# A change to a kernel

A Trainium2 kernel in raw Bass. Each change is traced through the code before it is run; then its result is given, and at the end why.

## The inputs

From the reference program:

~~~python
D_MODEL = 1024
BATCH = 1
SEQ = 512
DEPTH = 1
DEC_BATCH = 8
DEC_SEQ = 1
PAST_LEN = 2048
PAGE_SIZE = 128
SSD_EXPAND = 2
D_SSD = SSD_EXPAND * D_MODEL
SSD_HEAD_DIM = 64
SSD_HEADS = D_SSD // SSD_HEAD_DIM
SSD_GROUPS = 4
SSD_STATE = 128
CONV_WIDTH = 4
SSD_CHUNK = 128
D_XBC = D_SSD + 2 * SSD_GROUPS * SSD_STATE
ATT_HEAD_DIM = 64
ATT_SLOTS = 8
ATT_GROUPS = ((128, 1), (512, 4), (2048, 16))
N_ATT_GROUPS = 3
ATT_HEADS = ATT_SLOTS * N_ATT_GROUPS
D_ATT_QK = ATT_HEADS * ATT_HEAD_DIM
D_ATT = ATT_SLOTS * ATT_HEAD_DIM
ATT_SCALE = ATT_HEAD_DIM ** -0.5
ROPE_THETA = 10000.0
EPS = 1e-6
N_IN = D_SSD + D_XBC + SSD_HEADS + 3 * D_ATT_QK + D_ATT + 2 * D_MODEL
kernel_name = 'ssd_dilated_swa_gated_hybrid_step'
F32 = jnp.float32
_drawn_inputs = setup_inputs
def setup_inputs(seed: int = 0) -> dict:
    key = jax.random.key(seed)
    ks = jax.random.split(key, 24)
    nrm = jax.random.normal
    win_rows = [min(w, PAST_LEN) for (w, _) in ATT_GROUPS]
    dt0 = jnp.exp(jax.random.uniform(ks[0], (DEPTH, SSD_HEADS)) * (np.log(0.1) - np.log(0.001)) + np.log(0.001))
    return {
        'x_prompt': nrm(ks[1], (BATCH, SEQ, D_MODEL), F32),
        'x_sample': nrm(ks[2], (DEC_BATCH, DEC_SEQ, D_MODEL), F32),
        'state_conv': nrm(ks[3], (DEPTH, DEC_BATCH, CONV_WIDTH - 1, D_XBC), F32),
        'state_ssm': 0.1 * nrm(ks[4], (DEPTH, DEC_BATCH, SSD_HEADS, SSD_HEAD_DIM, SSD_STATE), F32),
        'cache_kv_w128': nrm(ks[5], (DEPTH, DEC_BATCH, win_rows[0], 2, ATT_SLOTS, ATT_HEAD_DIM), F32),
        'cache_kv_w512': nrm(ks[6], (DEPTH, DEC_BATCH, win_rows[1], 2, ATT_SLOTS, ATT_HEAD_DIM), F32),
        'cache_kv_w2048': nrm(ks[7], (DEPTH, DEC_BATCH, win_rows[2], 2, ATT_SLOTS, ATT_HEAD_DIM), F32),
        'norm_w': 1.0 + 0.02 * nrm(ks[8], (DEPTH, D_MODEL), F32),
        'w_in': nrm(ks[9], (DEPTH, D_MODEL, N_IN), F32) * D_MODEL ** -0.5,
        'conv_w': nrm(ks[10], (DEPTH, CONV_WIDTH, D_XBC), F32) * CONV_WIDTH ** -0.5,
        'conv_b': 0.01 * nrm(ks[11], (DEPTH, D_XBC), F32),
        'dt_bias': dt0 + jnp.log(-jnp.expm1(-dt0)),
        'a_log': jnp.log(jax.random.uniform(ks[12], (DEPTH, SSD_HEADS), F32, 1.0, 16.0)),
        'd_skip': 1.0 + 0.1 * nrm(ks[13], (DEPTH, SSD_HEADS), F32),
        'ssd_norm_w': 1.0 + 0.02 * nrm(ks[14], (DEPTH, D_SSD), F32),
        'q_norm_w': 1.0 + 0.02 * nrm(ks[15], (DEPTH, ATT_HEAD_DIM), F32),
        'k_norm_w': 1.0 + 0.02 * nrm(ks[16], (DEPTH, ATT_HEAD_DIM), F32),
        'w_ssd_br': nrm(ks[17], (DEPTH, D_SSD, D_MODEL), F32) * D_SSD ** -0.5,
        'w_att_br': nrm(ks[18], (DEPTH, D_ATT, D_MODEL), F32) * D_ATT ** -0.5,
        'w_out': nrm(ks[19], (DEPTH, D_MODEL, D_MODEL), F32) * D_MODEL ** -0.5,
    }
def setup_inputs(seed=0):
    import zlib
    import numpy as np
    out = dict(_drawn_inputs(seed))
    spreads = {}
    factors = {'conv_b': 3.33, 'ssd_norm_w': 5.87, 'q_norm_w': 8.0, 'k_norm_w': 3.327}
    for name, (base, spread) in spreads.items():
        noise = np.random.default_rng([zlib.crc32(name.encode()), seed]).standard_normal(out[name].shape)
        drawn = base * np.exp(spread * noise) if base else spread * noise
        out[name] = __import__('jax').numpy.asarray(drawn.astype(out[name].dtype))
    for name, factor in factors.items():
        out[name] = (out[name] * factor).astype(out[name].dtype)
    return out
~~~

## The kernel

This version passes the check below. Parts that the changes do not touch are left out, as marked.

~~~python
from contextlib import ExitStack
import numpy as np
import concourse.bass as bass
from concourse import mybir
F32 = mybir.dt.float32
F32R = mybir.dt.float32r
ALU = mybir.AluOpType
ACT = mybir.ActivationFunctionType
AX = mybir.AxisListType
P = 128
D = 1024
T = 512
B = 8
R = B + T
HALF = R // 2
KD = D // P
SLOT = 2048
NT = T // P
DSSD, GROUPS, NSTATE, HEADS = 2048, 4, 128, 32
DXBC = DSSD + 2 * GROUPS * NSTATE
UNITS = DSSD // P
PER_GROUP = UNITS // GROUPS
SLOTS, HD, NG = 8, 64, 3
DATT = SLOTS * HD
HP = SLOTS // 2
WINDOWS = (128, 512, 2048)
DILATIONS = (1, 4, 16)
EPS = 1e-6
EXP_LN = 6
SCALE = HD ** -0.5
TAPS = 4
XU = DXBC // P
S0 = TAPS - 1 + T
BUF = S0 + TAPS * B
CONV = BUF - (TAPS - 1)
CS = T + TAPS - 1
TAIL = (TAPS - 1) * (1 + B)
RING = 7
NKEYS = P
_SIZES = [DSSD, DXBC, HEADS, NG * DATT, NG * DATT, NG * DATT, DATT, D, D]
OFF = dict(zip(["z", "xbc", "dt", "q", "k", "v", "za", "gs", "ga"], np.cumsum([0] + _SIZES[:-1]).tolist()))
OFF_X, OFF_B, OFF_C = OFF["xbc"], OFF["xbc"] + DSSD, OFF["xbc"] + DSSD + GROUPS * NSTATE
# ... lines 43 to 55 left out
ITEMS = weight_items()
ITEM_AT = {it: i for i, it in enumerate(ITEMS)}
POOL_SPLITS = ()
BESIDE_HEADS = {1: {0: 7}, 2: {0: 7, 1: 5}}
SPREAD_FIRST = 5
SLOTS_S = 4
SHAPES = {"rm": (4, 512), "dt": (KD, P), "bs": (UNITS, P), "ba": (4, 512)}
def item_units(i):
    return tuple(range({"rm": 0, "dt": 1, "bs": 1, "ba": 4}.get(ITEMS[i][0], 2)))
def plan():
    out = [("squares",), ("split", 0), ("init",)]
    def proj(*item, unit=None):
        i = ITEM_AT[item]
        if i + 1 < len(ITEMS) and not unit and ("split", i + 1) not in out:
            out.append(("split", i + 1))
        units = item_units(i) if unit is None else (unit,)
        out.append(("proj", i, units))
        return ("use", i, units)
    za_uses = []
    def whole(*item):
        out.append(proj(*item))
# ... lines 77 to 103 left out
    def tiles(item, unit):
        use = proj(*item, unit=unit)
        _, i, units = out.pop()
        return [("proj", i, units, k) for k in range(KD)], use
    def pieces():
        for item, unit in ((("za", 1), 1), (("dt", 0), 0), (("bc", 0), 0)):
            ks, use = tiles(item, unit)
            for k in ks:
                out.append(k)
                if k is ks[-1] and item[0] == "za":
                    out.append(use)
                yield use
# ... lines 116 to 176 left out
    def visit(count):
        for step in visits[:count]:
            if step[1] and step[1] % PER_GROUP == 0:
                out.append(("sgroup", step[1] // PER_GROUP))
            out.append(step)
        del visits[:count]
# ... lines 183 to 187 left out
        for half in range(2):
# ... lines 189 to 205 left out
PLAN = plan()
PW_NORM, PW_CONV = 0, KD
PW_CONVB = PW_CONV + XU * TAPS
PW_SNORM = PW_CONVB + XU
PW_D = PW_SNORM + UNITS
PW_DTB, PW_ALOG = PW_D + UNITS, PW_D + UNITS + 1
PW_QW = PW_ALOG + 1
PW_KW = PW_QW + HD
NPARAM = PW_KW + HD
C_ID, C_CAUSAL, C_PREV, C_STRIDED, C_TRI = 0, P, 2 * P, 3 * P, 4 * P
C_PLACE = 5 * P
RT = 2 * NT + 1
C_COS = C_PLACE + 2 * SLOTS * B - B
C_SIN = C_COS + RT * HD // 2
NCONST = C_SIN + RT * HD // 2
class Bank:
    def __init__(self, tile, filled, freed):
        self.tile, self.filled, self.freed = tile, filled, freed
        self.uses, self.frees = {}, 0
    def take(self, pe, key):
        assert key not in self.uses, key
        if self.frees:
            pe.wait_ge(self.freed, self.frees)
        self.uses[key] = len(self.uses) + 1
        self.frees += 1
    def full(self, eng, key):
        eng.wait_ge(self.filled, self.uses[key])
class Chain:
    def __init__(self, eng, sem):
        self.eng, self.sem, self.n = eng, sem, 0
    def link(self, ins):
        self.n += 1
        ins.then_inc(self.sem, 1)
        self.eng.wait_ge(self.sem, self.n)
class Arena:
    def __init__(self, nc, base, end):
        self.nc, self.at, self.end = nc, base, end
    def tile(self, name, shape, dt=F32):
        t = self.nc.alloc_sbuf_tensor_at(name, shape, dt, offset=self.at)
        self.at += (int(np.prod(shape[1:])) * 4 + 31) // 32 * 32
        assert self.at <= self.end, (name, self.at, self.end)
        return t
def hybrid_kernel(nc, xT, wpack, params, consts, sel_in, state_conv, ssm_in, caches,
                  y_out, tail_out, ssmp_out, kvp_out, ssms_out, kvs_out):
    ctx = ExitStack()
    with ctx:
        def sem(name):
            return ctx.enter_context(nc.semaphore(name))
        def sb(name, shape, dt=F32):
            return ctx.enter_context(nc.sbuf_tensor(name, shape, dt))
# ... lines 256 to 258 left out
        raw = sb("w_raw", [P, 2, SLOT])
        wH = sb("wH", [P, 2, SLOT], F32R)
        wL = sb("wL", [P, 2, SLOT], F32R)
# ... lines 262 to 273 left out
        qS = a0.tile("qS", [B, 3, NG, T])
        oU = a0.tile("oU", [P, NG, HP, T])
        mst = a0.tile("mst", [P, NG, NT, SLOTS])
        lst = a0.tile("lst", [P, NG, NT, SLOTS])
        a1 = Arena(nc, a0.at, end)
        st = a1.tile("st", [P, 2, NT, T])
        qT = a1.tile("qT", [P, HP, T])
        kT = a1.tile("kT", [P, HP, T])
        vv = a1.tile("vv", [P, NT, T])
        ropeA = a1.tile("ropeA", [P, 2, RT, HD])
        ropeB = a1.tile("ropeB", [P, 2, RT, HD])
        pt_at = a1.at
        sq = a1.tile("sq", [P, 2, T])
        ss = a1.tile("ss", [P, 2, SLOTS])
        rst = a1.tile("rst", [P, 2, SLOTS])
        qn = a1.tile("qn", [P, T])
        t1 = a1.tile("t1", [P, T])
        t2 = a1.tile("t2", [P, T])
        Sx = a1.tile("Sx", [P, 2, 2 * NT - 1, P])
        PT = Arena(nc, pt_at, end).tile("PT", [P, 2, 2 * NT - 1, P])
        l2 = a1.tile("l2", [P, 2, NT - 1])
        mx2 = a1.tile("mx2", [P, 2, NT - 1])
        nm = a1.tile("nm", [P, 2, NT])
        ai = Arena(nc, a0.at, end)
        xw = ai.tile("xw", [P, KD, R])
        xsq = ai.tile("xsq", [P, KD, R])
        rs = ai.tile("rs", [P, R])
        a2 = Arena(nc, a0.at, end)
        sel = a2.tile("sel", [SLOTS, HP, P])
        selR = a2.tile("selR", [SLOTS, HP, P], F32R)
        mH_ = a2.tile("mH_", [SLOTS, NG, T], F32R)
        mT = a2.tile("mT", [SLOTS, NG, T])
        lT = a2.tile("lT", [SLOTS, NG, T])
        mL_ = nc.alloc_sbuf_tensor_at("mL_", [SLOTS, NG, T], F32R, offset=a2.at - 4 * NG * T)
        mm_ = a2.tile("mm_", [SLOTS, T])
        den = a2.tile("den", [SLOTS, T])
        dtmp = a2.tile("dtmp", [SLOTS, T])
        mtmp = a2.tile("mtmp", [P, T])
        ring = a2.tile("ring", [P, RING, T])
        KT = a2.tile("KT", [P, 2, HP, NKEYS])
        qd = a2.tile("qd", [P, NG * HP * B, 2])
        sS = a2.tile("sS", [P, NG, SLOTS, B])
        pself = a2.tile("pself", [B, NG, T])
        sself = a2.tile("sself", [B, NG, SLOTS])
        pS = a2.tile("pS", [SLOTS * B, NG * NKEYS + NG])
        Ms = a2.tile("Ms", [SLOTS * B, 1])
        nMs = a2.tile("nMs", [SLOTS * B, 1])
        ls = a2.tile("ls", [SLOTS * B, 1])
        pTs = a2.tile("pTs", [P, NG, SLOTS, B])
        pB = a2.tile("pB", [B, SLOTS, NG])
        SD = a2.tile("SD", [B, NG, SLOTS, B])
        gta = a2.tile("gta", [P, R])
        zg = a2.tile("zg", [P, HP, R])
        a3 = Arena(nc, base, end)
        ygn = a3.tile("ygn", [P, UNITS, R])
        ceil_ = a3.at
        XS = a3.tile("XS", [P, UNITS, B])
        ZS = a3.tile("ZS", [P, UNITS, B])
        BCS = a3.tile("BCS", [P, 2, GROUPS, B])
        dsb = a3.tile("dsb", [P, UNITS, 2 * B])
        gS = a3.tile("gS", [P, KD, R])
        Eb = nc.alloc_sbuf_tensor_at("Eb", [P, 2, 2, T], F32, offset=a3.at - 4 * 6 * R)
        kept_ = a3.at
        stc = a3.tile("stc", [P, XU, B, TAPS - 1])
        tail = a3.tile("tail", [P, XU, TAIL])
        buf = a3.tile("buf", [P, 2, BUF])
        cacc = a3.tile("cacc", [P, CONV])
        cth = a3.tile("cth", [P, CONV])
        wcv = a3.tile("wcv", [P, XU, TAPS + 1])
        BT = a3.tile("BT", [P, CONV])
        CT = a3.tile("CT", [P, CONV])
        xu = a3.tile("xu", [P, 3, CONV])
        Brm = a3.tile("Brm", [P, NT, P])
        CBm = a3.tile("CBm", [P, NT, P])
        zs = a3.tile("zs", [P, 2, R])
        ztn = a3.tile("ztn", [P, R])
        xdt = a3.tile("xdt", [P, NT, P])
        xdec = a3.tile("xdec", [P, NT, P])
        Lb = a3.tile("Lb", [P, 2, NT, P])
        dcol = a3.tile("dcol", [P, HEADS, NT])
        hst = a3.tile("hst", [P, 2, NT, P])
        dtrm = a3.tile("dtrm", [P, NT, 3, HEADS])
        nac = a3.tile("nac", [P, NT, HEADS])
        yb = a3.tile("yb", [P, T])
        sq2 = [nc.alloc_sbuf_tensor_at(f"sq2{i}", [P, T], F32, offset=kept_ - 4 * R * (2 - i)) for i in range(2)]
        sq2 += [a3.tile(f"sq2{i}", [P, T]) for i in range(2, PER_GROUP)]
        ac2 = a3.tile("ac2", [2 * HEADS, T], F32R)
        id2 = a3.tile("id2", [2 * HEADS, HEADS], F32R)
        idR = a3.tile("idR", [P, P], F32R)
        maskR = a3.tile("maskR", [P, P], F32R)
        ad = Arena(nc, base, ceil_)
        da = [ad.tile(f"da{i}", [HEADS, R]) for i in range(8)]
        onesm = ad.tile("onesm", [HEADS, T])
        acT = ad.tile("acT", [HEADS, T])
        dtT = ad.tile("dtT", [HEADS, R])
        decT = ad.tile("decT", [HEADS, T])
        dsS = ad.tile("dsS", [HEADS, 2 * B])
        Acol = ad.tile("Acol", [HEADS, 1])
        sel3 = ad.tile("sel3", [HEADS, UNITS, P])
# ... lines 373 to 375 left out
        oH = a4.tile("oH", [P, HP, R], F32R)
        oL = a4.tile("oL", [P, HP, R], F32R)
        mix = a4.tile("mix", [P, KD, R])
        late_ = a4.at
        Bsp = a4.tile("Bsp", [P, B, P])
        outer = a4.tile("outer", [P, B, P])
        sc = a4.tile("sc", [P, B, P])
        slots = [nc.alloc_sbuf_tensor_at(f"slot{i}", [P, B, P], F32, offset=oT_at + 4096 * i) for i in range(2)]
        slots += [a4.tile(f"slot{i}", [P, B, P]) for i in range(2, SLOTS_S)]
        XD = a4.tile("XD", [P, UNITS, B])
        cbp = a4.tile("cbp", [P, GROUPS, B])
        cbd = a4.tile("cbd", [P, GROUPS, B])
        y8 = a4.tile("y8", [P, UNITS, B])
        yt = a4.tile("yt", [P, UNITS, B])
        rs8 = a4.tile("rs8", [P, GROUPS, B])
# ... lines 391 to 393 left out
        mL = nc.alloc_sbuf_tensor_at("mL", [P, KD, R], F32R, offset=kept_)
        xres = nc.alloc_sbuf_tensor_at("xres", [P, KD, R], F32, offset=late_)
        outb = nc.alloc_sbuf_tensor_at("outb", [P, 2, R], F32, offset=late_ - 4 * KD * R)
        banks = [Bank(ctx.enter_context(nc.psum_tensor(f"bank{i}", [P, 512], F32)),
                      sem(f"filled{i}"), sem(f"freed{i}")) for i in range(8)]
        names = """squares_added ac_parts_ready act_order b_rows_ready b_spread_ready b_spread_used bc_samples_kept cache_shifted cached_v_used
            cb_products_ready chunk_decays_kept
            chunk_exps_ready constants_set conv_ready conv_rows_placed conv_state_loaded conv_summed
            conv_tail_kept conv_tail_stored conv_tanh conv_weights_ready
            decay_matrix_ready decay_rows_ready decays_ready dt_activations dt_operands dve_order even_head_summed
            gate_ready half_item_used head_pair_out head_scales_ready head_sums_ready
            k_stored keys_scored keys_turned last_state_ready log_decays_masked masked_cb_ready maxima_sums_ready
            merge_exponents merge_exps merge_weights mix_high_ready mix_low_ready mix_ready
            neg_max_ready norm_scale_ready o_high_ready o_low_ready out_ready phase_ended prev_probs_turned
            probs_ready probs_turned qk_columns_ready qk_normed qk_rows_ready qk_squared
            residual_loaded rope_sine_ready row_scale_ready rows_squared sample_decayed
            sample_dt_ready sample_exponents sample_exps sample_probs sample_probs_turned
            sample_q_ready sample_scores_kept sample_squares_ready sample_state_read
            sample_outer_ready sample_scale_ready sample_state_ready sample_xdt_ready sample_y_ready scaled_c_ready scaled_rows_ready selectors3_loaded
            selectors_loaded self_scores_ready state_stored0 state_stored1
            states_before_ready tables_loaded v_rows_ready v_stored weight_high_ready
            weight_low_ready weights_loaded0 weights_loaded1 x_high_ready x_low_ready xdt_ready
            x_samples_kept y_gated y_high_ready y_low_ready y_normed y_squared y_stored0 y_stored1 z_samples_kept z_silu_ready
            z_tanh_ready za_applied za_tanh_ready""".split()
        names += [f"rows_loaded{k}" for k in range(KD)]
        names += [f"cache_loaded{i}" for i in range(RING)]
        names += [f"state_{what}{i}" for what in ("loaded", "kept") for i in range(SLOTS_S)]
        S = {n: sem("s_" + n) for n in names}
        ends = {}
        def cm_units():
            out, c = {}, 0
            for i, it in enumerate(ITEMS):
                for s in item_units(i):
                    out[i, s] = c
                    c += 1
            return out
        CMU = cm_units()
        def cm_bank(i, s, hf):
            if ITEMS[i] == ("za", 0):
                return banks[((2, 3), (5, 7))[s][hf]]
            return banks[2 * (CMU[i, s] % 2) + hf]
        def wslot(w, i):
            k, n = SHAPES.get(ITEMS[i][0], (KD, 2 * P))
            return w[:, i % 2, 0:k * n].rearrange("p (k n) -> p k n", k=k)
        def qk_count(g, si, t):
            return (g * 2 + si) * (NT + 1) + t
        CV = {}
        for i, it in enumerate(ITEMS):
# ... lines 442 to 446 left out
        CV_BC = [CV[ITEM_AT["bc", g], 1][0] + 1 for g in range(GROUPS)]
        CV_X = [CV[ITEM_AT["x", u // 2], u % 2][0] + 1 for u in range(UNITS)]
        def pv_done(eng, n):
            if n % 2:
                g, hp = n // SLOTS, n % SLOTS // 2
                banks[6].full(eng, ("O", g, hp))
            else:
                eng.wait_ge(S["even_head_summed"], n // 2 + 1)
        def row_bank(g, s, t):
            return banks[BESIDE_HEADS.get(g, {}).get(t, t) if s == "q" else t]
        def spread_bank(i):
            return banks[((7, 5) if i < 2 else (7, 6) if i < SPREAD_FIRST else (4, 6))[i % 2]]
# ... lines 459 to 461 left out
        def _(pe):
            nbar = [0]
            turn_c = [0]
            def barrier():
                nbar[0] += 1
                pe.drain().then_inc(S["phase_ended"], 1)
                if nbar[0] < 3:
                    pe.wait_ge(S["phase_ended"], 5 * nbar[0])
            def row_columns(g, t):
                return slice(0, P) if t == NT else (slice(B + P * t, B + P * (t + 1)) if g == 0 else slice(B + t, R, NT))
            def proj_rows(i, g, s, half):
                for t in range(NT + 1):
                    if s == "q" and t in BESIDE_HEADS.get(g, {}):
                        continue
                    bk = row_bank(g, s, t)
                    if half == 0:
                        bk.take(pe, ("rm", g, s, t))
                    cols = row_columns(g, t)
                    for k in range(4):
                        kk = 4 * half + k
                        if t == 0 and (g, s) == (0, "q"):
                            pe.wait_ge(S["x_low_ready"], kk + 1)
                        for n, (a, b) in enumerate(((xH, wH), (xL, wH), (xH, wL))):
                            mm = pe.matmul(bk.tile[:, :], a[:, kk, cols], wslot(b, i)[:, k, :],
                                           start=(kk == 0 and n == 0), stop=(kk == KD - 1 and n == 2))
                    if half == 1:
                        mm.then_inc(bk.filled, 1)
                    elif t == NT:
                        mm.then_inc(S["half_item_used"], 1)
                ends[i] = (banks[NT].filled, banks[NT].uses["rm", g, s, NT]) if half else (S["half_item_used"], i // 2 + 1)
            def proj_cols(i, units, tile, kind, j):
                srcH, srcL = {"bs": (yH, yL), "ba": (oH, oL), "wo": (mH, mL)}.get(kind, (xH, xL))
# ... lines 494 to 496 left out
                for s in units:
# ... lines 498 to 501 left out
                    for k in range(nk) if tile is None else (tile,):
                        if kind == "bs" and j == 0:
                            pe.wait_ge(S["y_low_ready"], k + 1)
                        if kind == "wo" and j == 0 and s == 0:
                            pe.wait_ge(S["mix_low_ready"], k + 1)
                        for n, (w, x) in enumerate(((wH, srcH), (wH, srcL), (wL, srcH))):
                            for hf in range(2):
                                mm = pe.matmul(bk[hf].tile[:, 0:HALF], wslot(w, i)[:, k, s * P:(s + 1) * P],
# ... lines 510 to 514 left out
            for step in PLAN:
# ... lines 516 to 518 left out
                elif op == "init":
                    pe.wait_ge(S["constants_set"], 2)
                    pe.wait_ge(S["squares_added"], 1)
                    for hf in range(2):
                        banks[hf].take(pe, ("ms", hf))
                        pe.matmul(banks[hf].tile[:, 0:HALF], ones[:, :], xsq[:, 0, hf * HALF:(hf + 1) * HALF],
                                  start=True, stop=True).then_inc(banks[hf].filled, 1)
                elif op == "proj":
                    i = a[0]
                    pe.wait_ge(S["weight_low_ready"], i + 1)
                    it = ITEMS[i]
                    if it[0] == "rm":
                        proj_rows(i, *it[1:])
                    else:
                        proj_cols(i, a[1], a[2] if len(a) > 2 else None, *it)
                elif op == "rowtile":
                    g, t, kk = a
                    i = ITEM_AT["rm", g, "q", kk // 4]
                    pe.wait_ge(S["weight_low_ready"], i + 1)
                    bk = row_bank(g, "q", t)
                    if kk == 0:
                        bk.take(pe, ("rm", g, "q", t))
                    for n, (x, w) in enumerate(((xH, wH), (xL, wH), (xH, wL))):
                        mm = pe.matmul(bk.tile[:, :], x[:, kk, row_columns(g, t)], wslot(w, i)[:, kk % 4, :],
                                       start=(kk == 0 and n == 0), stop=(kk == KD - 1 and n == 2))
# ... lines 544 to 587 left out
                elif op == "values":
# ... lines 589 to 598 left out
                    for t in range(NT):
# ... lines 600 to 602 left out
                        if g == 0 and t > 0:
                            mm = pe.matmul(out, vv[:, t - 1, h * HD:(h + 1) * HD], PT[:, n % 2, NT + t - 1, :],
                                           start=False, stop=True, skip_group_check=True)
                    mm.then_inc(bk.filled if h % 2 else S["even_head_summed"], 1)
                elif op == "turnq":
                    banks[5].take(pe, ("qT",))
# ... lines 609 to 693 left out
                elif op == "dtrows":
                    pe.wait_ge(S["decay_rows_ready"], 1)
                    banks[4].take(pe, ("dtr",))
                    for c in range(NT):
# ... lines 698 to 780 left out
                elif op == "sgroup":
# ... lines 782 to 784 left out
                    for q, key in ((1, "Csp"), (0, "Bsp")):
                        for half in range(2):
                            bk = banks[(6, 4)[q] + half]
                            bk.take(pe, (key, g, half))
                            for c in range(4):
                                b = 4 * half + c
                                mm = pe.matmul(bk.tile[:, c * P:(c + 1) * P], BCS[:, q, g, b:b + 1].to_broadcast([P, P]), ident,
                                               start=True, stop=True)
# ... lines 793 to 795 left out
                    banks[6].take(pe, ("gn8",))
                    for k in range(PER_GROUP):
                        mm = pe.matmul(banks[6].tile[:, 0:GROUPS * B], mean_g[:, :],
                                       yt[:, :, :].rearrange("p (g k) b -> p k g b", k=PER_GROUP)[:, k, :, :],
                                       start=(k == 0), stop=(k == PER_GROUP - 1))
                    mm.then_inc(banks[6].filled, 1)
        @block.sync
        def _(sp):
            nbar, outs = 0, 0
            for k in range(KD):
                sp.dma_start(xw[:, k, :], xT[:, k, :]).then_inc(S[f"rows_loaded{k}"], 16)
            pieces = []
            for b in range(B):
                for g in (2, 1, 0):
                    w = WINDOWS[g]
                    for r in range(0, w - 1, 512):
                        pieces.append((g, b, r, min(512, w - 1 - r)))
            def shift(g, b, r, n):
                src = caches[g][b, r + 1:r + 1 + n].rearrange("r c -> (r c)").rearrange("(a x) -> a x", a=P)
                dst = kvs_out[g][b, r:r + n].rearrange("r c -> (r c)").rearrange("(a x) -> a x", a=P)
                sp.dma_start(dst, src).then_inc(S["cache_shifted"], 16)
            def load(i):
                it = ITEMS[i]
                if i >= 2:
                    sp.wait_ge(S["weight_low_ready"], i - 1)
                k, n = SHAPES.get(it[0], (KD, 2 * P))
                sp.dma_start(raw[:, i % 2, 0:k * n], wpack[i, :, 0:k * n]).then_inc(S[f"weights_loaded{i % 2}"], 16)
            per = -(-len(pieces) // (len(ITEMS) - 8))
            npieces = len(pieces)
            for step in PLAN:
                op, a = step[0], step[1:]
                if op == "barrier":
                    nbar += 1
# ... lines 829 to 868 left out
                elif op == "mix" and a[0] == 0:
                    for i in range(SLOTS_S):
                        sp.wait_ge(S[f"state_kept{i}"], 16 * (UNITS // SLOTS_S))
                    sp.wait_ge(S["sample_y_ready"], 1)
                    sp.dma_start(xres[:, :, :], xT).then_inc(S["residual_loaded"], 16)
            for j in range(KD):
                sp.wait_ge(S["out_ready"], j + 1)
# ... lines 876 to 887 left out
        def _(pool):
            nbar = 0
            outs = 0
            for step in PLAN:
# ... lines 892 to 903 left out
                elif op == "use" and a[1][:1] == (0,) and ITEMS[a[0] + 1:][:1] and ITEMS[a[0] + 1][0] in POOL_SPLITS:
                    i = a[0] + 1
                    pool.wait_ge(S["weight_high_ready"], i + 1)
                    pool.wait_ge(S["weight_low_ready"], i)
                    nc.gpsimd.tensor_tensor(wL[:, i % 2, :], raw[:, i % 2, :], wH[:, i % 2, :].bitcast(F32), ALU.subtract)\
                        .then_inc(S["weight_low_ready"], 1)
                elif op == "use" and ITEMS[a[0]][0] == "rm" and ITEMS[a[0]][3] == 1:
                    g, s = ITEMS[a[0]][1:3]
# ... lines 912 to 979 left out
        def _(act):
            nbar = 0
            ch = Chain(act, S["act_order"])
            A = nc.scalar.activation
            def cp(out, in_):
                return nc.scalar.copy(out, in_)
            def free(bk):
                act.sem_inc(bk.freed, 1)
            def both(i, s):
                for hf in range(2):
                    cm_bank(i, s, hf).full(act, ("cm", i, s, hf))
            def table(n):
                act.add_instruction(mybir.InstLoadActFuncSet(name=nc.get_next_instruction_name(), act_func_set_id=n, ins=[], outs=[]))
            table(EXP_LN)
            for step in PLAN:
                op, a = step[0], step[1:]
                if op == "barrier":
                    nbar += 1
                    act.drain().then_inc(S["phase_ended"], 1)
                    act.wait_ge(S["phase_ended"], 5 * nbar)
                elif op == "squares":
                    for k in range(KD):
                        act.wait_ge(S[f"rows_loaded{k}"], 16)
                        A(xsq[:, k, :], xw[:, k, :], ACT.Square).then_inc(S["rows_squared"], 1)
                elif op == "init":
                    act.wait_ge(S["constants_set"], 2)
                    for hf in range(2):
                        banks[hf].full(act, ("ms", hf))
                        ch.link(A(rs[:, hf * HALF:(hf + 1) * HALF], banks[hf].tile[:, 0:HALF], ACT.Ln, bias=epsc[:, 0:1], scale=1.0 / D))
                        free(banks[hf])
                    A(rs[:, :], rs[:, :], ACT.Exp, scale=-0.5).then_inc(S["row_scale_ready"], 1)
                    for k in range(KD):
                        act.wait_ge(S["scaled_rows_ready"], k + 1)
                        cp(xH[:, k, :], xw[:, k, :]).then_inc(S["x_high_ready"], 1)
                elif op == "split":
                    i = a[0]
                    k, n = SHAPES.get(ITEMS[i][0], (KD, 2 * P))
                    act.wait_ge(S[f"weights_loaded{i % 2}"], 16 * (i // 2 + 1))
                    if i >= 2:
                        act.wait_ge(*ends[i - 2])
                    cp(wH[:, i % 2, 0:k * n], raw[:, i % 2, 0:k * n]).then_inc(S["weight_high_ready"], 1)
                elif op == "use":
                    i = a[0]
                    it = ITEMS[i]
                    if it[0] == "rm" and it[3] == 1:
                        g, s = it[1:3]
                        if s == "v":
# ... lines 1027 to 1029 left out
                            for t in range(NT + 1):
                                banks[t].full(act, ("rm", g, s, t))
                                dst = qS[:, 2, g, :] if t == NT else vv[:, t, :]
                                cp(dst, banks[t].tile[0:B if t == NT else P, :]).then_inc(S["v_rows_ready"], 1)
                                act.wait_ge(S["v_rows_ready"], (NT + 1) * g + t + 1)
                                free(banks[t])
                            continue
                        si = "qk".index(s)
                        def square(t):
                            n = qk_count(g, si, t)
                            rows = B if t == NT else P
                            bk = row_bank(g, s, t)
                            bk.full(act, ("rm", g, s, t))
                            if n >= 2:
                                act.wait_ge(S["head_sums_ready"], n - 1)
                            A(sq[0:rows, n % 2, :], bk.tile[0:rows, :], ACT.Square, scale=HD ** -0.5).then_inc(S["qk_squared"], 1)
                        def root(t):
                            n = qk_count(g, si, t)
                            rows = B if t == NT else P
                            act.wait_ge(S["head_sums_ready"], n + 1)
                            ch.link(A(ss[0:rows, n % 2, :], ss[0:rows, n % 2, :], ACT.Ln, bias=epsc[0:rows, 0:1]))
                            if n >= 2:
                                act.wait_ge(S["qk_normed"], n - 1)
                            A(rst[0:rows, n % 2, :], ss[0:rows, n % 2, :], ACT.Exp, scale=-0.5).then_inc(S["head_scales_ready"], 1)
# ... lines 1054 to 1108 left out
                elif op == "turn":
# ... lines 1110 to 1116 left out
                    for t in range(NT):
                        bk = next(b for b in banks[5:8] if ("turn", g, si, t) in b.uses)
                        bk.full(act, ("turn", g, si, t))
                        cp(dst[:, :, t * P:(t + 1) * P], bk.tile[:, :].rearrange("p (h c) -> p h c", h=HP)).then_inc(S["qk_columns_ready"], 1)
                        act.wait_ge(S["qk_columns_ready"], (2 * g + si) * NT + t + 1)
                        free(bk)
# ... lines 1123 to 1134 left out
                elif op == "probs":
# ... lines 1136 to 1138 left out
                    if n >= 2:
                        pv_done(act, n - 2)
                    cp(PT[:, n % 2, 0:NT, :], banks[4].tile[:, :].rearrange("p (t c) -> p t c", t=NT)).then_inc(S["probs_turned"], 1)
                    act.wait_ge(S["probs_turned"], n + 1)
                    free(banks[4])
                elif op == "values" and a[1] % 2:
# ... lines 1145 to 1151 left out
                    else:
                        dst = dst.rearrange("p (t j) -> p t j", t=NT)
                    cp(dst, bk.tile[:, :].rearrange("p (t j) -> p t j", t=NT)).then_inc(S["head_pair_out"], 1)
                    act.wait_ge(S["head_pair_out"], g * HP + hp + 1)
                    free(bk)
                elif op == "key" and a[0] < B * NG:
# ... lines 1158 to 1160 left out
                    if n >= 2:
                        act.wait_ge(S["keys_scored"], n - 1)
                    cp(KT[:, n % 2, :, :], bk.tile[:, :].rearrange("p (h k) -> p h k", h=HP)).then_inc(S["keys_turned"], 1)
                    act.wait_ge(S["keys_turned"], n + 1)
                    free(bk)
# ... lines 1166 to 1175 left out
                elif op == "dt":
                    table(EXP_LN)
                    act.wait_ge(S["tables_loaded"], 32)
                    A(Acol[:, :], par[0:HEADS, PW_ALOG:PW_ALOG + 1], ACT.Exp).then_inc(S["dt_activations"], 1)
                    act.wait_ge(S["dt_operands"], 1)
                    A(da[2][:, :], da[1][:, :], ACT.Exp).then_inc(S["dt_activations"], 1)
                    act.wait_ge(S["dt_operands"], 2)
                    A(da[4][:, :], da[3][:, :], ACT.Ln).then_inc(S["dt_activations"], 1)
                    act.wait_ge(S["dt_operands"], 3)
                    A(dsS[:, 0:B], da[7][:, 0:B], ACT.Exp)
                    A(decT[:, :], decT[:, :], ACT.Exp).then_inc(S["decays_ready"], 1)
                elif op == "dtrows":
                    banks[6].full(act, ("dends",))
# ... lines 1189 to 1191 left out
                elif op == "bc":
                    g = a[0]
                    banks[4].full(act, ("Brm", g))
                    if g > 0:
                        banks[4].full(act, ("st", 4 * g - 1))
                    cp(Brm[:, :, :], banks[4].tile[:, :].rearrange("p (c n) -> p c n", c=NT)).then_inc(S["b_rows_ready"], 1)
                    act.wait_ge(S["b_rows_ready"], g + 1)
                    free(banks[4])
# ... lines 1200 to 1206 left out
                elif op == "ssdA":
                    u = a[0]
                    for e in range(2):
# ... lines 1210 to 1213 left out
                        for c in range(NT):
                            ins = A(Lb[:, e, c, :], banks[5 + e].tile[:, c * P:(c + 1) * P], ACT.Exp, bias=nac[:, c, n:n + 1])
                        ins.then_inc(S["decay_matrix_ready"], 1)
                        act.wait_ge(S["decay_matrix_ready"], n + 1)
                        free(banks[5 + e])
                elif op == "gsquare":
# ... lines 1220 to 1241 left out
                elif op == "oparts":
                    for hp in range(HP):
                        cp(oH[:, hp, :], oT[:, hp, :]).then_inc(S["o_high_ready"], 1)
                elif op == "sgroup":
                    g = a[0]
                    if g > 0:
                        act.wait_ge(S["sample_outer_ready"], PER_GROUP * g)
                    for half in range(2):
                        bk = banks[6 + half]
                        bk.full(act, ("Bsp", g, half))
                        cp(Bsp[:, 4 * half:4 * half + 4, :], bk.tile[:, :].rearrange("p (c n) -> p c n", c=4)).then_inc(S["b_spread_ready"], 1)
                        act.wait_ge(S["b_spread_ready"], 2 * g + half + 1)
                        free(bk)
                elif op == "sample":
# ... lines 1256 to 1261 left out
                elif op == "parts":
                    both(ITEM_AT["ga", 3], 1)
                    for u in range(UNITS):
                        if u == 0:
                            act.wait_ge(S["sample_y_ready"], 1)
                        cp(yH[:, u, :], ygn[:, u, :]).then_inc(S["y_high_ready"], 1)
                elif op == "mix":
                    k = a[0]
                    act.wait_ge(S["mix_ready"], k + 1)
                    cp(mH[:, k, :], mix[:, k, :]).then_inc(S["mix_high_ready"], 1)
        @block.vector
        def _(dve):
            nbar = 0
            ch = Chain(dve, S["dve_order"])
            V = nc.vector
            TT, TS, STT = V.tensor_tensor, V.tensor_scalar, V.scalar_tensor_tensor
            def free(bk):
                dve.sem_inc(bk.freed, 1)
# ... lines 1280 to 1282 left out
            for step in PLAN:
                op, a = step[0], step[1:]
                if op == "barrier":
# ... lines 1286 to 1288 left out
                    if nbar == 2:
# ... lines 1290 to 1293 left out
                        ch.link(TS(wcv[:, :, TAPS:TAPS + 1], par[:, PW_CONVB:PW_SNORM].unsqueeze(2), 0.5, None, ALU.mult))
                        dve.sem_inc(S["conv_weights_ready"], 1)
                elif op == "squares":
                    for k in range(1, KD):
# ... lines 1298 to 1300 left out
                            ch.link(ins)
                    ins.then_inc(S["squares_added"], 1)
                elif op == "init":
                    dve.wait_ge(S["tables_loaded"], 32)
                    dve.wait_ge(S["row_scale_ready"], 1)
                    for k in range(KD + 2):
                        if k < KD:
                            STT(out=xw[:, k, :], in0=xw[:, k, :], scalar=par[:, PW_NORM + k:PW_NORM + k + 1], in1=rs[:, :],
                                op0=ALU.mult, op1=ALU.mult).then_inc(S["scaled_rows_ready"], 1)
                        if k >= 2:
                            dve.wait_ge(S["x_high_ready"], k - 1)
                            TT(xL[:, k - 2, :], xw[:, k - 2, :], xH[:, k - 2, :].bitcast(F32), ALU.subtract).then_inc(S["x_low_ready"], 1)
                elif op == "rope":
                    cos = con[:, C_COS:C_SIN].rearrange("p (t d) -> p t d", d=32)
                    sin = con[:, C_SIN:NCONST].rearrange("p (t d) -> p t d", d=32)
                    for si, w0 in enumerate((PW_QW, PW_KW)):
                        for x in range(2):
                            own = par[:, w0 + 32 * x:w0 + 32 * x + 32].unsqueeze(1).to_broadcast([P, RT, 32])
                            other = par[:, w0 + 32 * (1 - x):w0 + 32 * (1 - x) + 32].unsqueeze(1).to_broadcast([P, RT, 32])
                            ch.link(TT(ropeA[:, si, :, 32 * x:32 * x + 32], cos, own, ALU.mult))
                            ch.link(STT(out=ropeB[:, si, :, 32 * x:32 * x + 32], in0=sin, scalar=-1.0 if x == 0 else 1.0,
                                        in1=other, op0=ALU.mult, op1=ALU.mult))
                elif op == "split":
                    i = a[0]
                    k, n = SHAPES.get(ITEMS[i][0], (KD, 2 * P))
                    if ITEMS[i][0] in POOL_SPLITS:
                        continue
                    dve.wait_ge(S["weight_high_ready"], i + 1)
                    if i and ITEMS[i - 1][0] in POOL_SPLITS:
                        dve.wait_ge(S["weight_low_ready"], i)
                    TT(wL[:, i % 2, 0:k * n], raw[:, i % 2, 0:k * n], wH[:, i % 2, 0:k * n].bitcast(F32), ALU.subtract)\
                        .then_inc(S["weight_low_ready"], 1)
                elif op == "use":
                    i = a[0]
                    it = ITEMS[i]
                    if it[0] == "rm" and it[3] == 1 and it[2] != "v":
                        g, s = it[1:3]
                        si = "qk".index(s)
                        def reduce(t):
                            n = qk_count(g, si, t)
                            rows = B if t == NT else P
                            dve.wait_ge(S["qk_squared"], n + 1)
                            if n >= 2:
                                dve.wait_ge(S["head_scales_ready"], n - 1)
                            V.tensor_reduce(ss[0:rows, n % 2, :], sq[0:rows, n % 2, :].rearrange("p (h d) -> p h d", h=SLOTS),
                                            AX.X, ALU.add).then_inc(S["head_sums_ready"], 1)
# ... lines 1347 to 1350 left out
                            def heads(x):
                                return x.rearrange("p (h d) -> p h d", h=SLOTS)
# ... lines 1353 to 1504 left out
                elif op == "merge":
# ... lines 1506 to 1514 left out
                    for g in range(NG):
                        TT(mT[:, g, :], mT[:, g, :], mm_[:, :], ALU.subtract).then_inc(S["merge_exponents"], 1)
                    dve.wait_ge(S["merge_exps"], 1)
                    ch.link(TT(den[:, :], mT[:, 0, :], lT[:, 0, :], ALU.mult))
# ... lines 1519 to 1569 left out
                elif op == "dt":
                    i = ITEM_AT["dt", 0]
                    for hf in range(2):
# ... lines 1573 to 1575 left out
                        free(bk)
                    STT(out=da[1][:, :], in0=da[0][:, :], scalar=-1.0, in1=da[0][:, :], op0=ALU.mult, op1=ALU.min).then_inc(S["dt_operands"], 1)
                    dve.wait_ge(S["dt_activations"], 2)
                    TS(da[3][:, :], da[2][:, :], 1.0, None, ALU.add).then_inc(S["dt_operands"], 1)
                    dve.wait_ge(S["dt_operands"], 2)
                    ch.link(TS(da[5][:, :], da[3][:, :], -1.0, None, ALU.add))
                    ch.link(TS(da[6][:, :], da[5][:, :], 0.0, None, ALU.is_equal))
# ... lines 1583 to 1585 left out
                    ch.link(TT(da[5][:, :], da[5][:, :], da[2][:, :], ALU.mult))
                    dve.wait_ge(S["dt_activations"], 3)
                    ch.link(TT(da[5][:, :], da[5][:, :], da[4][:, :], ALU.mult))
                    ch.link(TT(da[5][:, :], da[5][:, :], da[6][:, :], ALU.add))
# ... lines 1590 to 1595 left out
                    TT(decT[:, :].rearrange("p (c l) -> p c l", c=NT), ac3[:, :, P - 1:P].to_broadcast([HEADS, NT, P]), ac3,
                       ALU.subtract).then_inc(S["dt_operands"], 1)
                    ch.link(V.tensor_copy(ac2[0:HEADS, :], acT[:, :]))
                    for x in range(2):
# ... lines 1600 to 1606 left out
                    dve.sem_inc(S["ac_parts_ready"], 1)
                    dve.wait_ge(S["decays_ready"], 1)
                    TT(decT[:, :], decT[:, :], dtT[:, B:R], ALU.mult).then_inc(S["decay_rows_ready"], 1)
                elif op == "dtrows":
                    banks[4].full(dve, ("dtr",))
# ... lines 1612 to 1624 left out
                elif op == "ssdA":
# ... lines 1626 to 1637 left out
                    for e in range(2):
                        dve.wait_ge(S["decay_matrix_ready"], 2 * u + e + 1)
                        TT(Lb[:, e, :, :], Lb[:, e, :, :], CBm[:, :, :], ALU.mult).then_inc(S["masked_cb_ready"], 1)
                elif op == "ssdS":
# ... lines 1642 to 1681 left out
                elif op == "oparts":
                    for hp in range(HP):
                        dve.wait_ge(S["o_high_ready"], hp + 1)
                        TT(oL[:, hp, :], oT[:, hp, :], oH[:, hp, :].bitcast(F32), ALU.subtract).then_inc(S["o_low_ready"], 1)
                elif op == "sprep":
                    TT(cbp[:, :, :], BCS[:, 0, :, :], BCS[:, 1, :, :], ALU.mult).then_inc(S["cb_products_ready"], 1)
# ... lines 1688 to 1721 left out
                elif op == "parts":
                    for u in range(UNITS):
                        dve.wait_ge(S["y_high_ready"], u + 1)
                        TT(yL[:, u, :], ygn[:, u, :], yH[:, u, :].bitcast(F32), ALU.subtract).then_inc(S["y_low_ready"], 1)
                elif op == "mix":
                    k = a[0]
                    dve.wait_ge(S["mix_high_ready"], k + 1)
                    TT(mL[:, k, :], mix[:, k, :], mH[:, k, :].bitcast(F32), ALU.subtract).then_inc(S["mix_low_ready"], 1)
def _tables():
    con = np.zeros((P, NCONST), np.float32)
# ... lines 1732 to 1739 left out
    half = HD // 2
# ... lines 1741 to 1751 left out
def kernel(**inputs):
# ... lines 1753 to 1756 left out
    def rows_to_tiles(a, n):
        return np.ascontiguousarray(np.swapaxes(a.reshape(n, P, *a.shape[1:]), 0, 1))
    w_in, w_ssd, w_att, w_out = x["w_in"][0], x["w_ssd_br"][0], x["w_att_br"][0], x["w_out"][0]
    wpack = np.zeros((len(ITEMS), P, SLOT), f)
# ... lines 1761 to 1809 left out
    ap = {n: nc.dram_tensor(n, a.shape, F32, kind="ExternalInput").ap() for n, a in arrays.items()}
    ap.update({n: nc.dram_tensor(n, s, F32, kind="ExternalOutput").ap() for n, s in outs.items()})
# ... lines 1812 to 1827 left out
~~~

## The check

Each version is built for the chip and then run in the instruction-level simulator with its race detector on. The run must end, and the outputs must be finite and agree with the reference within bounds. A version can fail by a data race, a semaphore race, a deadlock, NaN or inf, wrong values, a read of memory that it has not written, or a refusal by the build. The simulator fills memory that was never written with NaN and refuses most reads of bytes that still belong to an earlier tile.

## Change 1, to the kernel above

~~~diff
--- before.py
+++ after.py
@@ -400,7 +400,7 @@
             cb_products_ready chunk_decays_kept
             chunk_exps_ready constants_set conv_ready conv_rows_placed conv_state_loaded conv_summed
             conv_tail_kept conv_tail_stored conv_tanh conv_weights_ready
-            decay_matrix_ready decay_rows_ready decays_ready dt_activations dt_operands dve_order even_head_summed
+            decay_matrix_ready decay_rows_ready decays_ready dt_activations dt_operands dve_order even_head_summed first_high_ready first_low_ready
             gate_ready half_item_used head_pair_out head_scales_ready head_sums_ready
             k_stored keys_scored keys_turned last_state_ready log_decays_masked masked_cb_ready maxima_sums_ready
             merge_exponents merge_exps merge_weights mix_high_ready mix_low_ready mix_ready
@@ -415,7 +415,7 @@
             weight_low_ready weights_loaded0 weights_loaded1 x_high_ready x_low_ready xdt_ready
             x_samples_kept y_gated y_high_ready y_low_ready y_normed y_squared y_stored0 y_stored1 z_samples_kept z_silu_ready
             z_tanh_ready za_applied za_tanh_ready""".split()
-        names += [f"rows_loaded{k}" for k in range(KD)]
+        names += [f"rows_loaded{k}" for k in range(KD)] + [f"first_rows_loaded{k}" for k in range(4)]
         names += [f"cache_loaded{i}" for i in range(RING)]
         names += [f"state_{what}{i}" for what in ("loaded", "kept") for i in range(SLOTS_S)]
         S = {n: sem("s_" + n) for n in names}
@@ -481,6 +481,8 @@
                         kk = 4 * half + k
                         if t == 0 and (g, s) == (0, "q"):
                             pe.wait_ge(S["x_low_ready"], kk + 1)
+                            if half == 0:
+                                pe.wait_ge(S["first_low_ready"], k + 1)
                         for n, (a, b) in enumerate(((xH, wH), (xL, wH), (xH, wL))):
                             mm = pe.matmul(bk.tile[:, :], a[:, kk, cols], wslot(b, i)[:, k, :],
                                            start=(kk == 0 and n == 0), stop=(kk == KD - 1 and n == 2))
@@ -525,7 +527,8 @@
                                   start=True, stop=True).then_inc(banks[hf].filled, 1)
                 elif op == "proj":
                     i = a[0]
-                    pe.wait_ge(S["weight_low_ready"], i + 1)
+                    if i:
+                        pe.wait_ge(S["weight_low_ready"], i + 1)
                     it = ITEMS[i]
                     if it[0] == "rm":
                         proj_rows(i, *it[1:])
@@ -802,8 +805,10 @@
         @block.sync
         def _(sp):
             nbar, outs = 0, 0
-            for k in range(KD):
+            for k in range(0, KD, 2):
                 sp.dma_start(xw[:, k, :], xT[:, k, :]).then_inc(S[f"rows_loaded{k}"], 16)
+            for k in range(4):
+                sp.dma_start(raw[:, 0, 512 * k:512 * (k + 1)], wpack[0, :, 512 * k:512 * (k + 1)]).then_inc(S[f"first_rows_loaded{k}"], 16)
             pieces = []
             for b in range(B):
                 for g in (2, 1, 0):
@@ -816,6 +821,8 @@
                 sp.dma_start(dst, src).then_inc(S["cache_shifted"], 16)
             def load(i):
                 it = ITEMS[i]
+                if i == 0:
+                    return
                 if i >= 2:
                     sp.wait_ge(S["weight_low_ready"], i - 1)
                 k, n = SHAPES.get(it[0], (KD, 2 * P))
@@ -990,6 +997,8 @@
                     cm_bank(i, s, hf).full(act, ("cm", i, s, hf))
             def table(n):
                 act.add_instruction(mybir.InstLoadActFuncSet(name=nc.get_next_instruction_name(), act_func_set_id=n, ins=[], outs=[]))
+            for k in range(1, KD, 2):
+                act.dma_start(xw[:, k, :], xT[:, k, :]).then_inc(S[f"rows_loaded{k}"], 16)
             table(EXP_LN)
             for step in PLAN:
                 op, a = step[0], step[1:]
@@ -1009,12 +1018,18 @@
                         free(banks[hf])
                     A(rs[:, :], rs[:, :], ACT.Exp, scale=-0.5).then_inc(S["row_scale_ready"], 1)
                     for k in range(KD):
+                        if k < 4:
+                            act.wait_ge(S[f"first_rows_loaded{k}"], 16)
+                            cp(wH[:, 0, 512 * k:512 * (k + 1)], raw[:, 0, 512 * k:512 * (k + 1)])\
+                                .then_inc(S["weight_high_ready"] if k == 3 else S["first_high_ready"], 1)
                         act.wait_ge(S["scaled_rows_ready"], k + 1)
                         cp(xH[:, k, :], xw[:, k, :]).then_inc(S["x_high_ready"], 1)
                 elif op == "split":
                     i = a[0]
                     k, n = SHAPES.get(ITEMS[i][0], (KD, 2 * P))
-                    act.wait_ge(S[f"weights_loaded{i % 2}"], 16 * (i // 2 + 1))
+                    if i == 0:
+                        continue
+                    act.wait_ge(S[f"weights_loaded{i % 2}"], 16 * (i // 2 + i % 2))
                     if i >= 2:
                         act.wait_ge(*ends[i - 2])
                     cp(wH[:, i % 2, 0:k * n], raw[:, i % 2, 0:k * n]).then_inc(S["weight_high_ready"], 1)
@@ -1307,6 +1322,14 @@
                         if k < KD:
                             STT(out=xw[:, k, :], in0=xw[:, k, :], scalar=par[:, PW_NORM + k:PW_NORM + k + 1], in1=rs[:, :],
                                 op0=ALU.mult, op1=ALU.mult).then_inc(S["scaled_rows_ready"], 1)
+                        if 1 <= k < 5:
+                            q = k - 1
+                            dve.wait_ge(*((S["first_high_ready"], k) if k < 4 else (S["weight_high_ready"], 1)))
+                            TT(wL[:, 0, 512 * q:512 * k], raw[:, 0, 512 * q:512 * k], wH[:, 0, 512 * q:512 * k].bitcast(F32),
+                               ALU.subtract).then_inc(S["first_low_ready"], 1)
+                            if k == 4:
+                                dve.wait_ge(S["first_low_ready"], 4)
+                                dve.sem_inc(S["weight_low_ready"], 1)
                         if k >= 2:
                             dve.wait_ge(S["x_high_ready"], k - 1)
                             TT(xL[:, k - 2, :], xw[:, k - 2, :], xH[:, k - 2, :].bitcast(F32), ALU.subtract).then_inc(S["x_low_ready"], 1)
@@ -1324,6 +1347,8 @@
                     i = a[0]
                     k, n = SHAPES.get(ITEMS[i][0], (KD, 2 * P))
                     if ITEMS[i][0] in POOL_SPLITS:
+                        continue
+                    if i == 0:
                         continue
                     dve.wait_ge(S["weight_high_ready"], i + 1)
                     if i and ITEMS[i - 1][0] in POOL_SPLITS:
~~~

### Trace

1. Hunks in order.
- H1, H2: new semaphores `first_high_ready`, `first_low_ready`, `first_rows_loaded0..3`.
- H3: PE `proj_rows` waits `first_low_ready >= k+1` at t=0, (g,s)=(0,"q"), half 0.
- H4: PE "proj" drops the `weight_low_ready` wait for i=0.
- H5: SP loads even `xw` rows only, then four 512-column pieces of `wpack[0]` into `raw[:,0]`.
- H6: `load(0)` returns, so `weights_loaded0` loses its first 16.
- H7: ACT issues the odd `xw` row loads.
- H8: ACT "init" copies `raw` to `wH` slot 0 in four pieces; split 0 is skipped; the `weights_loaded` threshold changes.
- H9: DVE "init" writes `wL` slot 0 in four pieces and increments `weight_low_ready` once by `sem_inc`.
- H10: DVE split 0 is skipped.

2. Is item 0 the one H3 guards? `weight_items` is left out. The printed `ends[i] = ... (S["half_item_used"], i // 2 + 1)` counts rm half-0 items as i = 0, 2, 4, and the `x_low_ready` wait sits in the (0,"q") projection, which therefore has to be the first. Both fit item 0 = ("rm",0,"q",0). `SHAPES["rm"] = (4, 512)` gives 2048 columns = SLOT, so pieces 0:512 to 1536:2048 cover the slot. `wslot(b,0)[:, k, :]` is exactly piece k.

3. H5, H7. Rows 0,2,4,6 come from SP and 1,3,5,7 from ACT. Each has its own `rows_loaded{k}` with one increment of 16, and "squares" still does `act.wait_ge(S[f"rows_loaded{k}"], 16)`. The Trainium skill, "DMA: Bandwidth & Descriptors", states that a DMA issued from ACT is HWDGE like one from SP and that casts need GpSimd; `xw`, `xT`, `raw` and `wpack` are all F32, so no cast arises. It also warns against two DMAs in flight on one semaphore; each new piece has its own. ACT's next instruction is `table(EXP_LN)`, with no operands.

4. H6, H8 thresholds. Slot 0 loads are now i = 2, 4, 6, giving `weights_loaded0` = 16, 32, 48. The formula `16 * (i // 2 + i % 2)` gives i=2: 16, i=4: 32, i=6: 48. Odd items: i=1: 16, i=3: 32, i=5: 48, equal to the old `16 * (i // 2 + 1)`. For even i=2m the count is 16m, up to the last item. Can two loads overlap on one semaphore? `load(i)` waits `weight_low_ready >= i-1`, which follows split i-2, so one load is in flight per slot.

5. ACT "init" by hand. k=0: wait `first_rows_loaded0`, copy piece 0, `first_high_ready` = 1; wait `scaled_rows_ready >= 1`, copy `xH[0]`. k=1 and k=2 bring `first_high_ready` to 2 and 3. k=3 copies piece 3 and makes `weight_high_ready` = 1. k=4..7 copy `xH` only. All increments of `first_high_ready` come from ACT engine instructions. The Trainium skill, "PSUM — Partial Sum Buffer", states that ScalarE and VectorE queues are strict FIFO and that an increment attached to an engine instruction fires at completion. The earlier pieces are in any case waited on individually by DVE.

6. DVE "init" by hand.
- k=0: STT, scaled=1.
- k=1: STT, scaled=2; wait `first_high_ready >= 1`; write `wL` 0:512, low=1.
- k=2: STT; wait high>=2; `wL` 512:1024; wait `x_high_ready >= 1`; `xL[0]`.
- k=3: wait high>=3; `wL` 1024:1536; `xL[1]`.
- k=4: wait `weight_high_ready >= 1`; `wL` 1536:2048, low=4; wait low>=4; `sem_inc(weight_low_ready)`; `xL[2]`.
- k=5..9: unchanged.
DVE reads `raw` piece q without its DMA semaphore, but ACT waited on that semaphore before the copy whose completion DVE waits on. The operands are all SBUF from partition 0 with the `bitcast(F32)` read of `wH`, the form of the existing split line, 512 fp32 columns each.

7. Is there a cycle? ACT piece k needs ACT step k-1, which needs scaled >= k, issued by DVE at the head of trip k-1. DVE trip k waits for piece k-1, which needs scaled >= k-1, issued at trip k-2. `x_high_ready >= k-1` needs ACT step k-2: piece k-2 and scaled >= k-1, both earlier. Every wait points backwards. ACT's earlier waits in "init" (banks "ms") depend on PE "init", which needs only `constants_set` and `squares_added`.

8. The standalone `dve.sem_inc(S["weight_low_ready"], 1)` is sequencer-side and signals no completion by itself. It is preceded by `dve.wait_ge(S["first_low_ready"], 4)`, which is met only when all four subtractions have completed. So value 1 means `wL` slot 0 is written and the reads of `raw` slot 0 by DVE, and transitively by ACT, are done.

9. Can different increments meet a wait on the shared counters? The plan begins squares, split 0, init, then split 1 and proj 0.
- `weight_high_ready`: increment 1 in ACT init k=3, increment 2 in ACT split 1, later in ACT's program. DVE's wait for >=1 could in principle see 2, which implies 1 in FIFO order. DVE split 1 waits >= 2.
- `weight_low_ready`: the `sem_inc` precedes, in DVE's program, the split 1 TT that makes 2. No earlier DVE instruction with an increment of this semaphore is in flight at the `sem_inc`. `POOL_SPLITS = ()` keeps Pool off it. Value i+1 still means item i is done, for PE's `i + 1`, "rowtile", and SP's `i - 1`.

10. H3, H4. PE at t=0, k=0..3 waits `x_low_ready >= kk+1` and `first_low_ready >= k+1` before the three matmuls that read `wH` and `wL` piece k. `first_low_ready >= k+1` implies ACT's copy of `wH` piece k through step 6. Tiles t=1..4 come after these waits on PE's stream. Is t=0 skipped? `BESIDE_HEADS.get(0, {})` is empty, so `continue` is not taken, and no rowtile belongs to g=0. PE reads piece 0 while DVE writes piece 2, a disjoint column range of the same tensor. Bank 0 is taken through `bk.take` after ACT's `free`, as printed.

11. Reuse of slot 0. `load(2)` overwrites `raw[:,0]` after `weight_low_ready >= 1`, closed by step 8; the four piece DMAs have all landed by then. ACT split 2 overwrites `wH[:,0]` after `ends[0]` = `half_item_used >= 1`; DVE's reads of `wH` are ordered through `weights_loaded0 >= 16`, which follows `load(2)`. DVE split 2 writes `wL[:,0]` after `weight_high_ready >= 3`, hence after `ends[0]`.

12. Removed blocks. ACT split 0 carried the `weights_loaded0` wait, replaced by four piece waits; DVE split 0 carried `weight_high_ready >= 1`, now at k=4. SP lines 829 to 868, which call `load`, and Pool's DMA lines are left out. Six semaphores are added; the named list has about 95, plus 16 bank, 8, 7 and 8, about 140 in all, against the 256 on the core, of which some are reserved. No SBUF or PSUM grows.

13. Weighing. No fault was found on the printed lines: counts agree, the waits form no cycle, and the values computed are the same. The riskiest new access is `load(2)` overwriting `raw[:,0]` on the strength of the standalone `sem_inc`, closed by `dve.wait_ge(S["first_low_ready"], 4)`; next is PE reading slot 0 without the whole-item wait, closed by `pe.wait_ge(S["first_low_ready"], k + 1)`. The version is forecast to pass.

Verdict before the run: it passes the check (chance of passing: 88 in 100).

### Result

The version passed the check. It also gave the right result on a Trainium2 chip.

## Why change 1 passed

A near version failed with a data race:

~~~text
RaceCondition: Single-core race (core 0)
WRITE(w_raw) without proper synchronization with prior op READ(w_raw) which is DVE instruction #11, but this WRITE is only synchronized with DVE instructions through #9. The current op is SDMA packets on HWDGE queue of SP (qSPDynamicHW) engines 0,1,2,3,4,5,6,7,8,9,10,11,12,13,14,15 (#8 on engine 0).
Prior Instruction I-11219 : DVE TensorTensor wait:S[s_first_high_ready]>=1 out=[dt.float32r@wL_set:[[4096, 128], [1, 512]]] in=[dt.float32@w_raw_set:[[4096, 128], [1, 512]], dt.float32@wH_set:[[4096, 128], [1, 512]]] op=AluOpType.subtract  update:S[s_first_low_ready]++1
[cut]
~~~

From that version to this one (the hunks that bear on the fault; 2 others are left out):

~~~diff
--- before.py
+++ after.py
@@ -1017,4 +1019,8 @@
                     A(rs[:, :], rs[:, :], ACT.Exp, scale=-0.5).then_inc(S["row_scale_ready"], 1)
                     for k in range(KD):
+                        if k < 4:
+                            act.wait_ge(S[f"first_rows_loaded{k}"], 16)
+                            cp(wH[:, 0, 512 * k:512 * (k + 1)], raw[:, 0, 512 * k:512 * (k + 1)])\
+                                .then_inc(S["weight_high_ready"] if k == 3 else S["first_high_ready"], 1)
                         act.wait_ge(S["scaled_rows_ready"], k + 1)
                         cp(xH[:, k, :], xw[:, k, :]).then_inc(S["x_high_ready"], 1)
@@ -1023,8 +1029,4 @@
                     k, n = SHAPES.get(ITEMS[i][0], (KD, 2 * P))
                     if i == 0:
-                        for q in range(4):
-                            act.wait_ge(S[f"first_rows_loaded{q}"], 16)
-                            cp(wH[:, 0, 512 * q:512 * (q + 1)], raw[:, 0, 512 * q:512 * (q + 1)]).then_inc(S["first_high_ready"], 1)
-                        act.sem_inc(S["weight_high_ready"], 1)
                         continue
                     act.wait_ge(S[f"weights_loaded{i % 2}"], 16 * (i // 2 + i % 2))
@@ -1321,4 +1323,12 @@
                             STT(out=xw[:, k, :], in0=xw[:, k, :], scalar=par[:, PW_NORM + k:PW_NORM + k + 1], in1=rs[:, :],
                                 op0=ALU.mult, op1=ALU.mult).then_inc(S["scaled_rows_ready"], 1)
+                        if 1 <= k < 5:
+                            q = k - 1
+                            dve.wait_ge(*((S["first_high_ready"], k) if k < 4 else (S["weight_high_ready"], 1)))
+                            TT(wL[:, 0, 512 * q:512 * k], raw[:, 0, 512 * q:512 * k], wH[:, 0, 512 * q:512 * k].bitcast(F32),
+                               ALU.subtract).then_inc(S["first_low_ready"], 1)
+                            if k == 4:
+                                dve.wait_ge(S["first_low_ready"], 4)
+                                dve.sem_inc(S["weight_low_ready"], 1)
                         if k >= 2:
                             dve.wait_ge(S["x_high_ready"], k - 1)
@@ -1340,9 +1350,4 @@
                         continue
                     if i == 0:
-                        for q in range(4):
-                            dve.wait_ge(S["first_high_ready"], q + 1)
-                            TT(wL[:, 0, 512 * q:512 * (q + 1)], raw[:, 0, 512 * q:512 * (q + 1)],
-                               wH[:, 0, 512 * q:512 * (q + 1)].bitcast(F32), ALU.subtract).then_inc(S["first_low_ready"], 1)
-                        dve.sem_inc(S["weight_low_ready"], 1)
                         continue
                     dve.wait_ge(S["weight_high_ready"], i + 1)
~~~

The weak point was the hand-over of `raw[:, 0]` to the next weight load. By the code, `load` waits `sp.wait_ge(S["weight_low_ready"], i - 1)`, so for i = 2 the value 1 must mean that the four DVE subtractions have finished reading the slot. That value comes from a standalone `dve.sem_inc(S["weight_low_ready"], 1)`. The Trainium skill, "PSUM — Partial Sum Buffer", states that the sequencer waits only for dispatch of earlier instructions and that an increment attached to the engine instruction fires at completion. The line `dve.wait_ge(S["first_low_ready"], 4)` closes the gap: each subtraction carries `.then_inc(S["first_low_ready"], 1)`, so 4 means all are complete.

The near version had the `sem_inc` directly after the loop over q, with no such wait. Its message names I-11219, the subtraction waiting `s_first_high_ready>=1` (piece q = 0, 512 columns, reading `w_raw`), against a write of `w_raw` from SP's queue. Among the printed writes of `raw`, the first that fits is `load(2)`: the DMA of piece 0 precedes the read, and the other pieces and slot 1 are disjoint from it. The write was synchronized with DVE only through #9, while the read was #11.

The near version also had a bare `act.sem_inc(S["weight_high_ready"], 1)`; here that increment rides on the k == 3 copy. No run shows that increment failing.

The trace in hindsight. Step 8 decided it: it named the standalone `sem_inc` and the wait `first_low_ready >= 4` that closes it, the pair on which the near version failed; step 11 applied it to `load(2)`. Two steps err without touching the verdict. Step 12 miscounts the semaphores: the named list held 109 before the change, and the total is now 154. Step 9 says that DVE's wait for `weight_high_ready >= 1` could see 2; it cannot, because ACT reaches split 1 only after `scaled_rows_ready >= 8`, which DVE raises after that wait. Step 2 inferred item 0 = ("rm",0,"q",0) with `weight_items` left out, and step 12 left SP's calls to `load` unseen. The passing check and the right result on the chip settle both, along with the legality of the loads issued from ACT in step 3.

To carry over. When one instruction with an attached `then_inc` is split into pieces and the old semaphore is raised by a standalone `sem_inc`, check that a wait for the completion of all pieces or an explicit drain stands before it, or that the increment rides on the last engine instruction. Then follow that semaphore to the DMA that next overwrites the buffer.
